# Two-layer modulated trunk with gated feed-forwards and four token mixers

A Trainium2 kernel in Tile, and a series of changes to it. Each change is traced through the code, then its result is given.

The kernel runs 320 tokens through two layers, each a feed-forward, a mixer block and a second feed-forward, with a layer norm modulated by `ada` parameters before each. `pump` streams weights on the sync queue into `raw` tiles; `split_hi` and `split_lo` turn each 1024-column unit into a high and a low float32r part, and `next_unit` keeps those splits ahead of the matmuls. Matmuls accumulate three partial products in PSUM tiles of tag `mm` (six slots), which `evac` gates and adds to the residual blocks. `acc_add` and `flush_q` gather the sums for the next norm in `accS` and `accQ`, and `ln_finish` turns them into mean and scale while reading `ada` weights. The body is traced under `tc.manual_schedule()`, and the framework derives the semaphore waits from tile accesses.

## The inputs

The reference program's inputs, by name, type and shape:

~~~text
x_prompt: float32 [1, 256, 1024]
x_sample: float32 [8, 8, 1024]
state_pool: float32 [2, 8, 15, 256]
state_sconv: float32 [2, 8, 2, 256]
state_dconv: float32 [2, 8, 30, 256]
c_prompt: float32 [1, 1024]
c_sample: float32 [8, 1024]
ln_in_g: float32 [1024]
ln_in_b: float32 [1024]
w_ada: float32 [2, 1024, 9216]
b_ada: float32 [2, 9216]
ffn1_w_gate: float32 [2, 1024, 2816]
ffn1_w_up: float32 [2, 1024, 2816]
ffn1_w_down: float32 [2, 2816, 1024]
w_in: float32 [2, 1024, 2048]
sgu_ln_g: float32 [2, 256]
sgu_ln_b: float32 [2, 256]
sgu_w: float32 [2, 4, 128, 128]
sgu_b: float32 [2, 4, 128]
pool_w: float32 [2, 4, 64, 64]
pool_scale: float32 [2, 256]
sconv_w: float32 [2, 3, 256]
dconv_w: float32 [2, 31, 256]
dconv_b: float32 [2, 256]
conv_ln_g: float32 [2, 256]
conv_ln_b: float32 [2, 256]
out_norm_g: float32 [2, 1024]
w_out: float32 [2, 1024, 1024]
ffn2_w_gate: float32 [2, 1024, 2816]
ffn2_w_up: float32 [2, 1024, 2816]
ffn2_w_down: float32 [2, 2816, 1024]
post_ln_g: float32 [2, 3, 1024]
post_ln_b: float32 [2, 3, 1024]
~~~

## The kernel

This version passes the check below. Parts that the changes do not touch are left out, as marked.

~~~python
import numpy as np
import concourse.bass as bass
import concourse.tile as tile
from concourse import mybir
F32 = mybir.dt.float32
F32R = mybir.dt.float32r
AF = mybir.ActivationFunctionType
ALU = mybir.AluOpType
PSUM = bass.MemoryType.PSUM
P = 128
DM = 1024
NK = DM // P
L = 2
DFF = 2816
NF = DFF // P
NP_ = 256
NB = 8
NT_S = 8
NS = NB * NT_S
N = NP_ + NS
ALPHA = float((2 * L) ** 0.25)
EPS = 1e-5
EPS_RMS = 1e-6
POOL_BUF = 15
WIN = (2, 4, 8, 16)
TOKB = ((0, 128), (128, 256), (192, 320))
UP = 44
DN = 22
U_FFN1 = 0
U_DN1 = UP
U_IN = UP + DN
U_OUT = U_IN + 16
U_FFN2 = U_OUT + 8
U_DN2 = U_FFN2 + UP
U_LAYER = U_DN2 + DN
RAW_BUFS = 5
SPLIT_BUFS = 6
LOOKAHEAD = 4
CH = 5
AHEAD = (2, 2, 4, 4, 7, 8, 10)
START = "aawaawaawaa"
FIRST = (4, 6, 7)
Z_PRE = (5, 6, 7, 7)
Z_POST = (5, 6, 6, 8)
ADA_LN = (4, 4, 4, 4, 4)
ADA_FFN = (12, 4, 8, 0)
ADA_IN = (8, 4)
ADA_OUT = (4, 4)
RUN = 2
LN_ADA = (3, 2, 3)
PRESUB = 3
WO_ORDER = (0, 1, 3, 2, 6, 5, 4, 7)
WO_GROUPS = (2, 1, 3, 0)
TAIL_SPLIT = (1, (0, 0, 0, 0, 1, 0, 0, 0), (0, 0, 0, 0, 0, 0, 0, 1))
MIX_SEQ = """
    pool0 hc0 xb1 up0 val vstat up1 gc0 gb0 vnorm cconv0 gc1 hc1 gb1 mean cconv1 sub sq4 ada6 ctaps0 ctaps1 cgate0
    cgate1 stat4 pow4 vgain ada2 sq2 bc4 norm swish stat2 sq3 sgu pow2 pool1 ada2 stat3 bc2 pow3 poolmm mul2 hi2
    sq1 sgate bc3 lo2 sq0 ada2 stat1 mul3 hi3 pow1 ko0 stat0 lo3 pow0 bc1 mul1 ko1 hi1 lo1 step step bc0 mul0 hi0
    ada18 ko2 lo0 ko3 ko4 ko5
""".split()
MIX_OPS = [(w.rstrip("0123456789"), int("0" + w.lstrip("abcdefghijklmnopqrstuvwxyz"))) for w in MIX_SEQ]
PE_UNIT, PE_ADA, DVE_SPLIT, DVE_TAP = 3.3, 0.99, 1.15, 0.465
DVE_COST = {"pool": 3.5, "vstat": 1.3, "vnorm": 0.1, "cconv": 0.5, "ctaps": 1.2, "cgate": 0.4, "vgain": 2.0, "sgate": 1.0,
            "mul": 0.9, "lo": 0.8, "sub": 0.8, "norm": 0.8}
def _pcols():
    cols, n = {}, 0
    def add(name, w):
        nonlocal n
        cols[name] = (n, n + w)
        n += w
    add("ln_in_g", 8)
# ... lines 72 to 86 left out
PC, PN = _pcols()
PLN = PC["b_ada0"][0]
PCHALF = PC["b_ada1"][0]
# ... lines 90 to 97 left out
ADA = ada_parts()
ADA_PIECES = []
# ... lines 100 to 104 left out
    def spread(lo, hi, n):
        runs = n // RUN
        assert n == runs * RUN
        for i in range(runs):
            u = lo + (i * (hi - lo)) // runs
            at[u] = at.get(u, 0) + RUN
# ... lines 111 to 121 left out
def ahead(u):
    return AHEAD[u] if u < len(AHEAD) else u + LOOKAHEAD + 1
class Stream:
    def __init__(self, kk):
# ... lines 126 to 154 left out
        self.keep = 0
        self.hold = False
        self.defer = False
        self.cur = None
        self.units = {}
        self.abg = []
        self.hook = None
    def pump(self):
        kk = self.kk
        while self.issued < len(self.items):
            i = self.issued
            if i >= RAW_BUFS and self.left[i - RAW_BUFS] > 0:
                break
            kind, n = self.items[i]
            t = kk.raw.tile([P, 2048], F32, tag="raw", name=f"raw{i}")
            src = kk.io["w_main"][n] if kind == "w" else kk.io["w_ada"][n]
            kk.nc.sync.dma_start(t, src)
            self.tiles[i] = t
            self.issued += 1
    def get(self, it):
        return self.tiles[self.index[it]]
    def done(self, it):
        i = self.index[it]
        self.left[i] -= 1
        if self.left[i] == 0:
            del self.tiles[i]
        self.pump()
    def split_hi(self, n):
        kk, out = self.kk, []
        while self.nsplit < min(n, self.total):
# ... lines 185 to 189 left out
            hi = kk.sp.tile([P, 1024], F32R, tag="whi", name=f"whi{s}")
            lo = kk.sp.tile([P, 1024], F32R, tag="wlo", name=f"wlo{s}")
# ... lines 192 to 195 left out
        return out
    def split_lo(self, todo):
        for it, raw, hi, lo in todo:
            self.kk.nc.vector.tensor_tensor(lo, raw, hi, op=ALU.subtract)
            self.done(it)
    def split_until(self, n):
        while self.nsplit < min(n, self.total):
            todo = self.split_hi(self.nsplit + 1)
            assert todo
            self.split_lo(todo)
    def open_budget(self, u=None):
        self.budget += 2 * self.at.pop(self.u + 1 if u is None else u, 0)
    def ada(self, n):
        for _ in range(min(n, self.budget)):
            self.kk.ada_mm(self.ada_next)
            self.ada_next += 1
            self.budget -= 1
    def next_unit(self):
# ... lines 214 to 220 left out
        self.u += 1
        todo = [] if self.hold else self.split_hi(ahead(self.u))
        if self.hook:
            self.hook(self.u % U_LAYER - U_IN, nada / 2)
        self.split_lo(todo)
        assert self.nsplit > self.u
        for _ in range(min(2, len(self.abg))):
# ... lines 228 to 230 left out
    def flush_abg(self, n):
        for _ in range(min(n, len(self.abg))):
            self.abg.pop(0)()
    def tile(self, n=1):
        if self.pos == 8:
            self.next_unit()
        assert self.pos + n <= 8
        hi, lo = self.cur
        a, b = self.pos * P, (self.pos + n) * P
        self.pos += n
        return hi[:, a:b], lo[:, a:b]
def sam(ap):
    return ap.rearrange("p (b t) -> p b t", t=NT_S)
class Kern:
    def __init__(self, tc, io, pools):
# ... lines 246 to 250 left out
        self.ada_done = set()
        self.tight = False
        self.st = Stream(self)
    def T(self, name, dt=F32):
        return self.big.tile([P, N], dt, tag="h", name=name)
    def mm(self, name, w=N):
        return self.ps.tile([P, w], F32, tag="mm", bufs=6, name=name)
    def rn(self, name):
        return self.ps.tile([P, 332], F32, tag="rn", bufs=2, name=name)
    def pc(self, name):
        a, b = PC[name]
        return self.par[:, a:b]
    def cbc(self, ap, n):
        return ap.unsqueeze(2).to_broadcast(list(ap.shape) + [n])
    def setup(self):
        nc, io = self.nc, self.io
        c = self.c
        xt = [self.sp.tile([P, DM], F32, tag="wlo", name=f"xt{b}") for b in range(3)]
        nc.sync.dma_start(xt[0], io["x"][0:128])
        nc.sync.dma_start(xt[1], io["x"][128:256])
        nc.sync.dma_start(xt[2][0:NS], io["x"][256:320])
        self.cs = c.tile([P, NK, 32], F32, name="cs")
        self.par = c.tile([P, PN], F32, name="par")
        self.ident = c.tile([P, P], F32, name="ident")
        self.sel = c.tile([P, 54], F32, name="sel")
        nc.scalar.dma_start(self.cs, io["cT"])
        nc.scalar.dma_start(self.par, io["par"])
        nc.gpsimd.dma_start(self.ident, io["ident"])
        nc.gpsimd.dma_start(self.sel, io["sel"])
        self.st.pump()
        nc.scalar.activation(self.cs, self.cs, AF.Silu)
        self.o1024 = c.tile([P, P], F32, name="o1024")
        nc.vector.memset(self.o1024, 1.0 / 1024)
        self.k1024 = self.o1024[:, 0:1]
        self.o256 = c.tile([P, P], F32, name="o256")
        nc.vector.memset(self.o256, 1.0 / 256)
        self.mhalf = c.tile([P, 3], F32, name="mhalf")
        nc.vector.memset(self.mhalf, -0.5)
        for l in range(L):
            a0 = PC[f"b_ada{l}"][0]
            v = self.par[:, a0:a0 + 72].rearrange("p (i s k) -> p i s k", s=3, k=8)[:, :, 1:3, :]
            nc.vector.tensor_scalar(v, v, 1.0, None, op0=ALU.add)
        self.ada_sb = [c.tile([P, 72, 9], F32, name=f"ada{l}") for l in range(L)]
        mv = c.tile([P, 3, 2], F32, name="mvx")
        rs = c.tile([P, 6], F32, name="rsx")
        nc.vector.memset(mv, 1.0)
        for b in range(3):
            n = P if b < 2 else NS
            bs = self.t.tile([P, 2, 6], F32, tag="bsx", bufs=2, name=f"bsx{b}")
# ... lines 300 to 302 left out
        nc.vector.tensor_scalar(rs[:, 0:3], mv[:, :, 1], EPS, None, op0=ALU.add)
        nc.gpsimd.tensor_tensor(rs[:, 3:6], rs[:, 0:3], self.mhalf, op=ALU.pow)
        for b in range(3):
            n = P if b < 2 else NS
# ... lines 307 to 313 left out
        def turn(k):
            pt = pts[k] = self.mm(f"xtp{k}", 332)
            for b in range(3):
                n = P if b < 2 else NS
                nc.tensor.transpose(pt[:, b * P:b * P + n], xt[b][:n, k * P:(k + 1) * P], self.ident[:n, :n])
        def land(k):
            z = c.tile([P, N], F32, tag="res", bufs=8, name=f"x{k}")
# ... lines 321 to 329 left out
        turn(1)
        todo = st.split_hi(1)
        self.ada_adv(2)
        land(0)
        land(1)
        self.ada_adv(3)
        for k in range(2, 6):
            turn(k)
        return zs, todo, turn, land
    def setup2(self):
        nc, c = self.nc, self.c
        self.apar = c.tile([P, PLN], F32, name="apar")
        nc.vector.tensor_scalar(self.apar, self.par[:, :PLN], ALPHA, None, op0=ALU.mult)
        pm = self.rn("bmean")
        nc.tensor.matmul(pm[:, 0:PLN], self.o1024, self.apar, start=True, stop=True)
        t = c.tile([P, PLN], F32, name="bm")
        nc.vector.tensor_copy(t, pm[:, 0:PLN])
# ... lines 347 to 352 left out
    def layer_consts(self, l):
        nc, io, c = self.nc, self.io, self.c
        self.wsT = c.tile([P, 4, P], F32, tag="wsT", name=f"wsT{l}")
        nc.sync.dma_start(self.wsT, io["wsT"][:, l])
        self.wsS = c.tile([P, 4, 64], F32, tag="wsS", name=f"wsS{l}")
        nc.sync.dma_start(self.wsS, io["wsS"][:, l])
        self.pw = c.tile([P, 2, P], F32, tag="pw", name=f"pw{l}")
        nc.sync.dma_start(self.pw, io["pw"][:, l])
        self.sgln = c.tile([P, 2, 256], F32, tag="sgln", name=f"sgln{l}")
        nc.sync.dma_start(self.sgln, io["sgln"][:, l])
        self.sgb = c.tile([P, 2, P], F32, tag="sgb", name=f"sgb{l}")
        nc.sync.dma_start(self.sgb, io["sgb"][:, l])
        if l == 0:
            self.inv = c.tile([P, 2, 17], F32, name="inv")
            nc.sync.dma_start(self.inv, io["inv"])
        nc.gpsimd.affine_select(self.wsT, self.wsT, pattern=[[0, 4], [1, P]], compare_op=ALU.is_ge,
                                fill=0.0, base=0, channel_multiplier=-1)
        nc.gpsimd.affine_select(self.wsS, self.wsS, pattern=[[0, 4], [8, 8], [1, 8]], compare_op=ALU.is_ge,
                                fill=0.0, base=64, channel_multiplier=-1)
    def ada_mm(self, h):
# ... lines 373 to 398 left out
    def ada_adv(self, stage, frm=0):
        nc = self.nc
        for e in self.pend:
            n, ps, ev, s = e
            l, part, m0, nm = ADA[n]
            ng = 2 if nm == 2 else 4
            w, nj, ne = nm // ng * P, nm // ng, 9 * ng
            sel = self.sel[:, 0:36] if ng == 4 else self.sel[:, 36:54]
            if s < frm:
                continue
            if s < 1 <= stage:
                ev = self.t.tile([P, 256], F32, tag="adev", bufs=2, name=f"adev{n}")
                nc.scalar.copy(ev[:, 0:w], ps[:, 0:w])
                e[2], e[3] = ev, 1
            if e[3] < 2 <= stage:
                for j in range(nj):
                    nc.tensor.matmul(ps[:, 256 + ne * j:256 + ne * j + ne], ev[:, j * P:(j + 1) * P], sel,
                                     start=True, stop=True)
                e[3] = 2
            if e[3] < 3 <= stage:
                m = part * 8 + m0
                a0 = PC[f"b_ada{l}"][0] + m
                o = self.ada_sb[l][:, m:m + nm, :].rearrange("p (g j) e -> p j g e", j=nj)
                b = self.par[:, a0:a0 + nm].rearrange("p (g j) -> p j g", j=nj)
                s_ = ps[:, 256:256 + ne * nj].rearrange("p (j g e) -> p j g e", j=nj, e=9)
                nc.vector.tensor_tensor(o, s_, b.unsqueeze(3).to_broadcast([P, nj, ng, 9]), op=ALU.add)
                e[3] = 3
                self.ada_done.add((l, part, m0))
        self.pend = [e for e in self.pend if e[3] < 3]
    def ada_step(self):
        for st in (3, 2, 1):
            self.ada_adv(st, st - 1)
    def modpars(self, l, i, gname, bname, ks):
# ... lines 432 to 436 left out
        if k0 == 0:
            self.A = self.t.tile([P, NK, 9], F32, tag="modA", bufs=2, name=f"A{l}{i}")
            self.B = self.t.tile([P, NK, 9], F32, tag="modB", bufs=2, name=f"B{l}{i}")
        s1 = self.t.tile([P, NK, 9], F32, tag="mods", bufs=1, name=f"s{l}{i}{k0}")
# ... lines 441 to 447 left out
    def gate(self, l, i, half):
# ... lines 449 to 452 left out
        G = self.t.tile([P, NK, 9], F32, tag="G", bufs=1, name=f"G{l}{i}")
        self.nc.vector.tensor_scalar(G, src, 0.5, None, op0=ALU.mult)
        return G
    def stat(self, S, col, srcs, w):
        n = len(srcs)
        for j, (a, b) in enumerate(TOKB):
            for i, src in enumerate(srcs):
                self.nc.tensor.matmul(S[:, col + j:col + j + 1], src[:, a:b], w, start=(i == 0), stop=(i == n - 1))
    def acc_init(self, nm):
        self.nm = nm
        self.qlast = None
        self.accS = self.t.tile([P, N], F32, tag="accS", bufs=1, name="S" + nm)
        self.accQ = self.t.tile([P, N], F32, tag="accQ", bufs=1, name="Q" + nm)
    def square(self, src, nm):
        q = self.t.tile([P, N], F32, tag="sq", bufs=2, name="sq" + nm)
        self.nc.scalar.activation(q, src, AF.Square)
        return q
    def acc_add(self, m, d):
        if m == 0:
            self.d0 = d
            self.nc.scalar.activation(self.accQ, d, AF.Square)
            return
        self.flush_q()
        self.qlast = (self.d0 if m == 1 else self.accS, d, self.square(d, f"{self.nm}{m}"))
    def flush_q(self):
        if self.qlast is not None:
            s, d, q = self.qlast
            self.nc.vector.tensor_tensor(self.accS, s, d, op=ALU.add)
            self.nc.vector.tensor_tensor(self.accQ, self.accQ, q, op=ALU.add)
            self.qlast = None
    def ln_finish(self, zs, ahead_=PRESUB):
        nc, st, nm = self.nc, self.st, self.nm
        V = nc.vector.tensor_tensor
        dl = zs[NK - 1]
        st.open_budget()
        n = ahead(st.u)
        def split(k):
            st.split_lo(st.split_hi(min(st.nsplit + k, n)))
        q7 = self.square(dl, nm + "7")
        V(self.accS, self.accS, dl, op=ALU.add)
        V(self.accQ, self.accQ, q7, op=ALU.add)
        todo = st.split_hi(min(st.nsplit + 1, n))
        rt, nt = self.rn("rb" + nm), self.rn("nb" + nm)
        v = self.t.tile([P, 9], F32, tag="lnv", bufs=2, name="v" + nm)
        S, Q = nt[:, 320:323], rt[:, 320:323]
        st.ada(LN_ADA[0])
        self.stat(S, 0, [self.accS], self.k1024)
        nc.vector.tensor_copy(v[:, 0:3], S)
        V(v[:, 6:9], v[:, 0:3], v[:, 0:3], op=ALU.mult)
        self.stat(Q, 0, [self.accQ], self.k1024)
        V(v[:, 3:6], Q, v[:, 6:9], op=ALU.subtract)
        nc.vector.tensor_scalar(v[:, 3:6], v[:, 3:6], 0.0, EPS, op0=ALU.max, op1=ALU.add)
        r = self.t.tile([P, 3], F32, tag="lnr", bufs=2, name="r" + nm)
        nc.gpsimd.tensor_tensor(r[:, 0:3], v[:, 3:6], self.mhalf, op=ALU.pow)
        st.split_lo(todo)
        self.bcast(v[:, 0:3], nt)
        for k in range(ahead_):
            V(zs[k], zs[k], nt[:, 0:N], op=ALU.subtract)
        split(1)
        st.ada(LN_ADA[1])
        self.bcast(r[:, 0:3], rt)
        self.ada_adv(1)
        split(1)
        self.ada_adv(2)
        st.ada(LN_ADA[2])
        return rt[:, 0:N], nt[:, 0:N]
    def bcast(self, r, ps):
        for j, (o, a, b) in enumerate(((0, 0, 128), (128, 0, 128), (256, 64, 128))):
            self.nc.tensor.matmul(ps[:, o:o + b - a], r[:, j:j + 1].to_broadcast([P, P]), self.ident[:, a:b],
                                  start=True, stop=True)
    def z_begin(self, zs, rb, mb, nm):
        self.zs, self.rb_, self.mb_, self.zn = zs, rb, mb, nm
        self.xhi, self.xlo = [], []
    def z_pair(self, k0, lead=False):
        nc = self.nc
        ks = (k0, k0 + 1)
        V = nc.vector.tensor_tensor
        xs, his, los = {}, {}, []
        groups = [(k0,), (k0 + 1,)] if lead else [ks]
        for k in ks:
            xs[k] = self.c.tile([P, N], F32, tag="xf", bufs=3, name=f"xf{self.zn}{k}")
            his[k] = self.c.tile([P, N], F32R, tag="xhi", bufs=8, name=f"xhi{self.zn}{k}")
        for grp in groups:
# ... lines 536 to 543 left out
            for k in grp:
                V(sam(xs[k][:, NP_:N]), sam(xs[k][:, NP_:N]), self.cbc(self.B[:, k, 1:9], NT_S), op=ALU.add)
            first = lead and grp[0] == k0
            for k in grp:
                for o in (his, xs) if first else (xs,):
                    nc.scalar.activation(o[k][:, 0:NP_], self.zs[k][:, 0:NP_], AF.Identity,
                                         scale=self.A[:, k, 0:1], bias=self.B[:, k, 0:1])
                    if first and o is his:
                        nc.scalar.copy(his[k][:, NP_:N], xs[k][:, NP_:N])
            if not first:
                for k in grp:
                    nc.scalar.copy(his[k], xs[k])
        for k in ks:
            lo = self.c.tile([P, N], F32R, tag="xlo", bufs=8, name=f"xlo{self.zn}{k}")
# ... lines 558 to 561 left out
    def z_lo(self, los):
        for lo, x, hi in los:
            self.nc.vector.tensor_tensor(lo, x, hi, op=ALU.subtract)
    def residual(self, gname, bname):
        for k in range(NK):
            z = self.zs[k]
            g0, b0 = PC[gname][0] + k, PC[bname][0] + k
            self.st.abg.append(lambda z=z, g0=g0, b0=b0: self.nc.scalar.activation(
                z, z, AF.Identity, scale=self.apar[:, g0:g0 + 1], bias=self.apar[:, b0:b0 + 1]))
        return self.zs
    def acc3(self, ps, w, x, first, last):
        (hi, lo), (xh, xl) = w, x
        mm = self.nc.tensor.matmul
        mm(ps, hi, xh, start=first, stop=False)
        mm(ps, hi, xl, start=False, stop=False)
        mm(ps, lo, xh, start=False, stop=last)
    def kouter(self, x, banks, first, last, mid=None):
        mm = self.nc.tensor.matmul
        ws = [self.st.tile() for _ in banks]
        xh, xl = x
        for w, b in zip(ws, banks):
            mm(b, w[0], xh, start=first, stop=False)
            mm(b, w[1], xh, start=False, stop=False)
        if mid:
            mid()
        for w, b in zip(ws, banks):
            mm(b, w[0], xl, start=False, stop=last)
    def xk(self, k):
        return self.xhi[k], self.xlo[k]
    def zchunk(self, nm, n, mid=None):
        st = self.st
        self.z_lo(self.z_pair(0, lead=True))
        self.ada_adv(1)
        banks = [self.mm(f"zc{nm}{i}") for i in range(n)]
        st.defer = st.hold = True
        u0 = st.u + 1
        for k in range(0, NK, 2):
            todo = st.split_hi(u0 + Z_PRE[k // 2])
            if k + 2 < NK:
                los = self.z_pair(k + 2)
                st.split_lo(todo)
                self.z_lo(los)
            else:
                st.split_lo(todo)
            st.split_until(u0 + Z_POST[k // 2])
            self.kouter(self.xk(k), banks, k == 0, False)
            if k == 2:
                st.defer = False
                self.ada_adv(3)
            if k == 4 and mid:
                mid()
            self.kouter(self.xk(k + 1), banks, False, k + 2 == NK)
        st.hold = False
        return banks
    def zchunk0(self, nm, gb, todo, turn, land):
        st = self.st
        def quarter(q):
            self.modpars(0, 0, gb[0], gb[1], (2 * q, 2 * q + 2))
            self.z_lo(self.z_pair(2 * q, lead=True))
        st.defer = True
        self.modpars(0, 0, gb[0], gb[1], (0, 2))
        los = self.z_pair(0, lead=True)
        st.split_lo(todo)
        self.z_lo(los)
        for k in range(2, 6):
# ... lines 627 to 629 left out
        def piece():
            st.ada(2)
            self.ada_adv(1)
        for q in range(4):
            if q < 3:
                piece()
            self.kouter(self.xk(2 * q), banks, q == 0, False, piece if q < 3 else None)
            if q < 3:
                self.ada_adv(3)
                quarter(q + 1)
            self.kouter(self.xk(2 * q + 1), banks, False, q == 3)
            if q < 2:
                turn(6 + q)
                land(6 + q)
            if q < 3:
                st.split_until(FIRST[q])
        st.defer = False
        st.keep = 0
        return banks
    def proj(self, p):
        for k in range(NK):
            self.acc3(p, self.st.tile(), self.xk(k), k == 0, k == NK - 1)
        return p
    def ffn(self, nm, G, gb, mid, late, first):
        nc, st = self.nc, self.st
        hs = []
        with self.tc.tile_pool(name="h" + nm, bufs=2 * NF) as self.big:
            return self.ffn_body(nm, G, gb, mid, late, first, hs)
    def ffn_body(self, nm, G, gb, mid, late, first, hs):
        nc, st = self.nc, self.st
        def glu(m, pg, pu):
            sg = self.t.tile([P, N], F32, tag="sg", bufs=2, name=f"sg{nm}{m}")
# ... lines 662 to 667 left out
            hs.append((hi, lo))
        if first:
            b = self.zchunk0(nm, gb, *first)
            self.setup2()
        else:
# ... lines 673 to 684 left out
        for m in range(NK):
# ... lines 686 to 691 left out
            for k in range(NF):
                if m == NK - 1 and k == NF // 2:
                    late()
                self.acc3(po, st.tile(), hs[k], k == 0, k == NF - 1)
# ... lines 696 to 702 left out
    def evac(self, po, G, d, m):
        nc = self.nc
        t = self.t.tile([P, N], F32, tag="sg", bufs=2, name=f"evs{self.nm}{m}")
        if m == NK - 1:
            self.flush_q()
            nc.vector.tensor_tensor(sam(t[:, NP_:N]), sam(po[:, NP_:N]), self.cbc(G[:, m, 1:9], NT_S), op=ALU.mult)
            nc.vector.scalar_tensor_tensor(d[:, 0:NP_], po[:, 0:NP_], G[:, m, 0:1], d[:, 0:NP_],
                                           op0=ALU.mult, op1=ALU.add)
            nc.vector.tensor_tensor(d[:, NP_:N], d[:, NP_:N], t[:, NP_:N], op=ALU.add)
            return
        nc.vector.tensor_tensor(sam(t[:, NP_:N]), sam(po[:, NP_:N]), self.cbc(G[:, m, 1:9], NT_S), op=ALU.mult)
        nc.scalar.activation(t[:, 0:NP_], po[:, 0:NP_], AF.Copy, scale=G[:, m, 0:1])
        self.flush_q()
        nc.vector.tensor_tensor(d, d, t, op=ALU.add)
    def rms_sq(self, nm, ys):
        out = []
        for j in range(2):
            q = self.mp.tile([P, N], F32, tag="rsq", bufs=4, name=f"sqrm{nm}{j}")
# ... lines 721 to 723 left out
    def rms_mul(self, l, grp, ys, rb):
        ong = self.pc(f"ong{l}")
        for j in range(2):
            kk = grp * 2 + j
            self.nc.vector.scalar_tensor_tensor(ys[j], ys[j], ong[:, kk:kk + 1], rb[:, 0:N], op0=ALU.mult, op1=ALU.mult)
    def rms_hi(self, l, grp, ys):
        res = []
        for j in range(2):
            if self.win_left:
                hi = self.mp.tile([P, N], F32R, tag="mhi", bufs=4, name=f"mh{l}{grp}{j}")
                lo = self.mp.tile([P, N], F32R, tag="mlo", bufs=4, name=f"ml{l}{grp}{j}")
            else:
                hi = self.c.tile([P, N], F32R, tag="xhi", bufs=8, name=f"mh{l}{grp}{j}")
                lo = self.c.tile([P, N], F32R, tag="xlo", bufs=8, name=f"ml{l}{grp}{j}")
# ... lines 738 to 740 left out
    def rms_lo(self, ys, res):
        for j in range(2):
            self.nc.vector.tensor_tensor(res[j][1], ys[j], res[j][0], op=ALU.subtract)
    def mixers(self, l, gb, G, late):
        with self.tc.tile_pool(name=f"mix{l}", bufs=1) as self.mp:
            return self.mix_body(l, gb, G, late)
    def mix_body(self, l, gb, G, late):
        nc, st, io, tp, mp = self.nc, self.st, self.io, self.t, self.mp
        nm = f"m{l}"
        par = self.par
        outs = []
        V = nc.vector
        def Y(name):
            return mp.tile([P, N], F32, tag="y", bufs=8, name=name)
        eD, cD, eB, eBs, eC, eCs = [], [], [], [], [], []
        for j in range(2):
            a = mp.tile([P, 286], F32, name=f"eD{l}{j}")
            b = mp.tile([P, 40, 38], F32, tag="cD", bufs=2, name=f"cD{l}{j}")
            nc.gpsimd.memset(a[:, 0:30], 0.0)
            nc.gpsimd.dma_start(b[:, 32:40, 0:30], io["pre_d"][:, l, j])
            eD.append(a)
            cD.append(b)
        for j in range(2):
            for lst, lss, w, nme in ((eB, eBs, 15, "b"), (eC, eCs, 2, "c")):
                a = mp.tile([P, w + NP_], F32, name=f"e{nme}{l}{j}")
                b = mp.tile([P, NB, w + 8], F32, name=f"es{nme}{l}{j}")
                nc.gpsimd.memset(a[:, 0:w], 0.0)
                nc.gpsimd.dma_start(b[:, :, 0:w], io["pre_" + nme][:, l, j])
                lst.append(a)
                lss.append(b)
        def sig_table():
            t = mp.tile([P, 1], F32, name=f"sgt{l}")
            nc.scalar.activation(t, self.mhalf[:, 0:1], AF.Sigmoid)
        banks = self.zchunk(nm, CH, sig_table)
        ga, gg = banks[0:2], banks[2:4]
        w0 = PC[f"dcw{l}"][0]
        b0 = PC[f"dcb{l}"][0]
        aD = [mp.tile([P, N], F32, name=f"aD{l}{j}") for j in range(2)]
        sgs = []
        for j in range(2):
            sg = tp.tile([P, N], F32, tag="sg", bufs=2, name=f"sgm{l}{j}")
            nc.scalar.activation(sg, gg[j], AF.Sigmoid)
            sgs.append(sg)
        for j in range(2):
            V.tensor_tensor(eD[j][:, 30:286], ga[j][:, 0:NP_], sgs[j][:, 0:NP_], op=ALU.mult)
# ... lines 786 to 793 left out
        def dtap(i, j):
            o = aD[j].rearrange("p (c t) -> p c t", t=8)
            wv = par[:, w0 + 2 * i + j:w0 + 2 * i + j + 1]
            return lambda: V.scalar_tensor_tensor(o, cD[j][:, :, i:i + 8], wv, o, op0=ALU.mult, op1=ALU.add)
        taps = [dtap(i, j) for i in range(1, 31) for j in range(2)]
        self.credit = 1.5
        def hook(u, nada):
            self.credit = min(self.credit, 1.0) + PE_UNIT + PE_ADA * nada - DVE_SPLIT
            while taps and self.credit > 0.0:
                taps.pop(0)()
                self.credit -= DVE_TAP
        st.hook = hook
        def bcopy(j, px):
            nc.scalar.copy(eB[j][:, 15:271], px[:, 0:NP_])
            nc.scalar.copy(eBs[j][:, :, 15:23], sam(px[:, NP_:N]))
            outs.append((io["o_bp"][l, j], eB[j][:, 256:271]))
            outs.append((io["o_bs"][l, j], eBs[j][:, :, 8:23]))
        yA, yB, yC, pl, gu, mix, vs = [], [], [], [], [], {}, {}
        def pool(j):
# ... lines 813 to 815 left out
            sp = [mp.tile([P, 271], F32, tag="sp", bufs=2, name=f"s{i}p{l}{j}") for i in range(2)]
            ss = [mp.tile([P, NB, 23], F32, tag="ss", bufs=2, name=f"s{i}s{l}{j}") for i in range(2)]
# ... lines 818 to 834 left out
        def pool_mm():
            for jj in range(2):
                pb = self.mm(f"pb{l}{jj}")
                nc.tensor.matmul(pb, self.pw[:, jj, :], pl[jj], start=True, stop=True)
                yb = pl[jj]
                a = PC[f"psc{l}"][0] + jj
# ... lines 841 to 843 left out
        mv = tp.tile([P, 3, 2], F32, tag="mv", bufs=1, name=f"mv{l}")
        rv = tp.tile([P, 9], F32, tag="rv", bufs=1, name=f"rva{l}")
        def value():
            pv = [self.mm(f"pv{l}{b}", 256) for b in range(3)]
            for k in range(NK):
                hi, lo = st.tile(2)
                for b, (s, e) in enumerate(TOKB):
                    f, la = k == 0, k == NK - 1
                    nc.tensor.matmul(pv[b], self.xhi[k][:, s:e], hi, start=f, stop=False)
                    nc.tensor.matmul(pv[b], self.xhi[k][:, s:e], lo, start=False, stop=False)
                    nc.tensor.matmul(pv[b], self.xlo[k][:, s:e], hi, start=False, stop=la)
            for b in range(3):
                v = mp.tile([P, 256], F32, name=f"v{l}{b}")
                nc.scalar.activation(v, pv[b], AF.Gelu)
                vb.append(v)
        def up(j):
            pu = self.proj(self.mm(f"u{l}{j}"))
            g = Y(f"gu{l}{j}")
            nc.scalar.activation(g, pu, AF.Gelu)
            gu.append(g)
        def v_stat():
            for b in range(3):
                bs = tp.tile([P, 6], F32, tag="bs", bufs=3, name=f"bs{l}{b}")
                V.bn_stats(bs, vb[b])
                V.bn_aggr(mv[:, b, :], bs)
            V.tensor_scalar(rv[:, 0:3], mv[:, :, 1], EPS, None, op0=ALU.add)
            nc.gpsimd.tensor_tensor(rv[:, 3:6], rv[:, 0:3], self.mhalf, op=ALU.pow)
        def v_norm():
            V.scalar_tensor_tensor(rv[:, 6:9], mv[:, :, 0], -1.0, rv[:, 3:6], op0=ALU.mult, op1=ALU.mult)
            for b in range(3):
                nc.scalar.activation(vb[b], vb[b], AF.Identity, scale=rv[:, 3 + b:4 + b], bias=rv[:, 6 + b:7 + b])
        def v_gain():
            for i, op in ((0, ALU.mult), (1, ALU.add)):
                for b in range(3):
                    V.tensor_tensor(vb[b], vb[b], self.sgln[:, i, :], op=op)
            outs.append((io["o_vp"][l], vb[1]))
            outs.append((io["o_vs"][l], vb[2][64:128, :]))
        pts = []
        def spatial():
            for jj in range(2):
                pt = self.mm(f"pm{l}{jj}")
                for hh in range(2):
                    h = 2 * jj + hh
                    o = pt[64 * hh:64 * hh + 64]
                    for cc in range(2):
                        nc.tensor.matmul(o[:, cc * P:(cc + 1) * P], vb[cc][:, h * 64:(h + 1) * 64],
                                         self.wsT[:, h, :], start=True, stop=True)
                    nc.tensor.matmul(o[:, NP_:N], vb[2][64:128, h * 64:(h + 1) * 64],
                                     self.wsS[64:128, h, :], start=True, stop=True)
                pts.append(pt)
        def spatial_gate():
            for jj, pt in enumerate(pts):
                y = tp.tile([P, N], F32, tag="sg", bufs=2, name=f"yA{l}{jj}")
# ... lines 897 to 905 left out
        def cgin(j):
            pgc = self.proj(self.mm(f"gc{l}{j}"))
            g = tp.tile([P, N], F32, tag="sg", bufs=2, name=f"gcs{l}{j}")
            nc.scalar.copy(g, pgc)
            gcs.append(g)
        def chin(j):
            phc.append(self.proj(self.mm(f"hc{l}{j}")))
        def cbin(j):
            p = self.proj(self.mm(f"gb{l}{j}"))
            g = Y(f"gbs{l}{j}")
            nc.scalar.copy(g, p)
            pgb.append(g)
# ... lines 918 to 928 left out
        def ctaps(j):
            e, es, y = eC[j], eCs[j], yC[j]
            for i in (1, 2):
                wv = par[:, s0 + 2 * i + j:s0 + 2 * i + j + 1]
                for o, s in ((y[:, 0:NP_], e[:, i:i + NP_]), (sam(y[:, NP_:N]), es[:, :, i:i + 8])):
                    V.scalar_tensor_tensor(o, s, wv, o, op0=ALU.mult, op1=ALU.add)
        def cgate(j):
            V.tensor_tensor(yC[j], yC[j], pgb[j], op=ALU.mult)
# ... lines 937 to 943 left out
        def mx(k):
            return mix[WO_GROUPS[k // 2]][k % 2]
        def ko(k):
            if k == 0:
                banks.extend(self.mm(f"wo{l}{m}") for m in range(CH))
                self.tight = True
            self.kouter(mx(k), banks, k == 0, False)
        def mean(_):
            while taps:
                taps.pop(0)()
            rr[5] = self.rn(f"cmn{l}")
            for j in range(2):
                nc.tensor.matmul(rr[5][:, 0:N], self.o256, aD[j], start=(j == 0), stop=(j == 1))
        def sub(_):
            for j in range(2):
                V.tensor_tensor(aD[j], aD[j], rr[5][:, 0:N], op=ALU.subtract)
        def sq(grp):
            qs[grp] = self.rms_sq(f"{l}{grp}", ys[grp])
        def stat(grp):
            rr[grp] = self.rn(f"rr{l}{grp}")
            self.stat(rr[grp][:, 320:323], 0, qs[grp], self.o256[:, 0:1])
        def pw_(grp):
            v = rv_[grp] = tp.tile([P, 6], F32, tag="rmv", bufs=4, name=f"rv{l}{grp}")
            V.tensor_scalar(v[:, 0:3], rr[grp][:, 320:323], EPS if grp == 4 else EPS_RMS, None, op0=ALU.add)
            nc.gpsimd.tensor_tensor(v[:, 3:6], v[:, 0:3], self.mhalf, op=ALU.pow)
        def bc(grp):
            self.bcast(rv_[grp][:, 3:6], rr[grp])
        def mul(grp):
            self.rms_mul(l, grp, ys[grp], rr[grp])
        def hi(grp):
            mix[grp] = self.rms_hi(l, grp, ys[grp])
        def lo(grp):
            self.rms_lo(ys[grp], mix[grp])
        def norm(_):
            for j in range(2):
                V.tensor_tensor(aD[j], aD[j], rr[4][:, 0:N], op=ALU.mult)
        def swish(_):
            for j in range(2):
                g0, b0 = PC[f"clg{l}"][0] + j, PC[f"clb{l}"][0] + j
                nc.scalar.activation(aD[j], aD[j], AF.Silu, scale=par[:, g0:g0 + 1], bias=par[:, b0:b0 + 1])
        def ada(n):
            for _ in range(n):
                self.ada_step()
                st.ada(1)
# ... lines 988 to 996 left out
        def taps_(n):
            for _ in range(min(n, len(taps))):
                taps.pop(0)()
                self.credit -= DVE_TAP
        ops = {"xb": win(lambda _: bcopy(1, self.proj(self.mm(f"xb{l}1")))), "val": win(lambda _: value()), "up": win(up),
# ... lines 1002 to 1005 left out
               "sgate": lambda _: spatial_gate(), "ko": ko, "ada": ada, "step": lambda _: self.ada_step()}
        for nme, arg in MIX_OPS:
            ops[nme](arg)
            self.credit -= DVE_COST.get(nme, 0.0)
        st.ada(999)
        self.tight = False
        st.keep = 0
        self.ada_adv(3)
        Gt = G()
        self.acc_init(nm)
        st.flush_abg(99)
        st.hook = None
        st.hold = True
        def split(n):
            st.split_until(min(st.nsplit + n, ahead(st.u) + 1))
        split(TAIL_SPLIT[0])
        late()
        for i, m in enumerate(WO_ORDER):
            po = banks[m] if m < CH else self.mm(f"wo{l}{m}")
            for k in range(6 if m < CH else 0, NK):
                self.acc3(po, st.tile(), mx(k), k == 0, k == NK - 1)
            split(TAIL_SPLIT[1][i])
            self.evac(po, Gt, xs[m], m)
            if m < NK - 1:
                self.acc_add(m, xs[m])
            split(TAIL_SPLIT[2][i])
            if i == 2:
                for dst, src in outs:
                    nc.sync.dma_start(dst, src)
        mix.clear()
        st.hold = False
        return xs
    def run(self):
        nc = self.nc
        xs, *rest = self.setup()
        gname, bname = "ln_in_g", "ln_in_b"
        for l in range(L):
            def late(l=l, i=1):
                self.ada_adv(3)
                if i < 3:
                    self.modpars(l, i, f"pg{l}{i - 1}", f"pb{l}{i - 1}", (0, NK))
                elif l + 1 < L:
                    self.modpars(l + 1, 0, f"pg{l}2", f"pb{l}2", (0, NK))
            if l == 0:
                self.z_begin(xs, None, None, "f0")
            else:
                self.z_begin(xs, *self.ln_finish(xs), f"f{l}")
            xs = self.ffn(f"f{l}", lambda: self.gate(l, 0, True), (gname, bname),
                          lambda: self.layer_consts(l), late, rest if l == 0 else None)
            gname, bname = f"pg{l}0", f"pb{l}0"
            self.z_begin(xs, *self.ln_finish(xs), f"m{l}")
            xs = self.mixers(l, (gname, bname), lambda: self.gate(l, 1, False), lambda: late(i=2))
            gname, bname = f"pg{l}1", f"pb{l}1"
            self.z_begin(xs, *self.ln_finish(xs), f"h{l}")
            xs = self.ffn(f"h{l}", lambda: self.gate(l, 2, True), (gname, bname), lambda: None,
                          lambda: late(i=3), None)
            gname, bname = f"pg{l}2", f"pb{l}2"
        rb, mb = self.ln_finish(xs, 4)
        for i, d in enumerate(xs):
# ... lines 1065 to 1068 left out
            else:
                nc.scalar.activation(d, d, AF.Identity, scale=g, bias=b)
            nc.sync.dma_start(self.io["yT"][:, i, :], d)
            if i + 4 < NK:
                nc.vector.tensor_tensor(xs[i + 4], xs[i + 4], mb, op=ALU.subtract)
def tile_trunk(tc, io):
    with tc.tile_pool(name="raw", bufs=RAW_BUFS) as raw, \
         tc.tile_pool(name="sp", bufs=SPLIT_BUFS) as sp, \
         tc.tile_pool(name="c", bufs=1) as c, \
         tc.tile_pool(name="t", bufs=1) as t, \
         tc.tile_pool(name="ps", bufs=1, space=PSUM) as ps:
        with tc.manual_schedule():
            Kern(tc, io, (raw, sp, c, t, ps)).run()
def _tiles(w):
    k, m = w.shape
    return w.reshape(k // P, P, m // P, P).transpose(0, 2, 1, 3)
# ... lines 1085 to 1095 left out
def _mix_tiles(wi, wo):
# ... lines 1097 to 1100 left out
    at = {"xb": 4, "val": 2, "up": 0, "gc": 8, "hc": 10, "gb": 6}
    for nme, j in MIX_OPS:
        if nme in at:
            for k in range(NK):
                out += [i[k, at[nme] + q] for q in ((0, 1) if nme == "val" else (j,))]
    ks = [2 * g + j for g in WO_GROUPS for j in range(2)]
    for k in ks[:6]:
        out += [o[k, m] for m in range(CH)]
    for m in WO_ORDER:
        out += [o[k, m] for k in (ks[6:] if m < CH else ks)]
    return out
def _layout(a):
# ... lines 1113 to 1138 left out
    def put(name, v):
        s, e = PC[name]
        par[:, s:e] = v.reshape(e - s, P).T
# ... lines 1142 to 1155 left out
    io["par"] = par
    io["ident"] = np.eye(P, dtype=f32)
    sel = np.zeros((P, 54), f32)
    for g in range(4):
        for j in range(9):
            sel[32 * g + j, 9 * g + j] = 1.0
            sel[32 * g + j, 36 + 9 * (g % 2) + j] = 1.0
    io["sel"] = sel
    inv = np.zeros((P, 2, 17), f32)
    pos = np.arange(17)
# ... lines 1166 to 1182 left out
    io["sgb"] = np.repeat(sb.transpose(2, 0, 1, 3), 64, axis=0)
    for nme, key, w in (("d", "state_dconv", 30), ("b", "state_pool", 15), ("c", "state_sconv", 2)):
        s = a[key].reshape(L, NB, w, 2, P)
        io["pre_" + nme] = s.transpose(4, 0, 3, 1, 2)
    return {k: np.ascontiguousarray(v) for k, v in io.items()}
_OUTS = {
    "yT": (P, NK, N),
    "o_vp": (L, P, 256),
    "o_vs": (L, NS, 256),
    "o_bp": (L, 2, P, 15),
    "o_bs": (L, 2, P, NB, 15),
    "o_cp": (L, 2, P, 2),
    "o_cs": (L, 2, P, NB, 2),
    "o_dp": (L, 2, P, 30),
    "o_ds": (L, 2, P, NB, 30),
}
def kernel(**inputs):
    import concourse.bacc as _bacc
    from concourse.bass_utils import run_bass_kernel_spmd as _run
    arrays = _layout({k: np.asarray(v) for k, v in inputs.items()})
    nc = _bacc.Bacc("TRN2", target_bir_lowering=False, num_devices=1)
    io = {}
    for name, v in arrays.items():
        io[name] = nc.dram_tensor("in_" + name, v.shape, mybir.dt.from_np(v.dtype), kind="ExternalInput").ap()
    for name, s in _OUTS.items():
        io[name] = nc.dram_tensor("out_" + name, s, F32, kind="ExternalOutput").ap()
    with tile.TileContext(nc) as tc:
        tile_trunk(tc, io)
    r = _run(nc, [{"in_" + k: v for k, v in arrays.items()}], core_ids=[0]).results[0]
    g = {k: np.asarray(r["out_" + k]) for k in _OUTS}
    y = g["yT"].transpose(1, 0, 2).reshape(DM, N).T
    def stp(v, w):
        return np.ascontiguousarray(v.reshape(L, DM // 4, w).transpose(0, 2, 1))[:, None]
    def sts(v, w):
        return np.ascontiguousarray(v.reshape(L, DM // 4, NB, w).transpose(0, 2, 3, 1))
    return (
        np.ascontiguousarray(y[:NP_]).reshape(1, NP_, DM),
        np.ascontiguousarray(y[NP_:]).reshape(NB, NT_S, DM),
# ... lines 1221 to 1227 left out
~~~

## The check

Each version is built for the chip and then run in the instruction-level simulator with its race detector on. The run must end, and the outputs must be finite and agree with the reference within bounds. A version can fail by a data race (a PSUM bank conflict among them), a semaphore race, a deadlock, NaN or inf, wrong values, a read of memory that it has not written, or a refusal by the build. The simulator fills memory that was never written with NaN and refuses most reads of bytes that still belong to an earlier tile. Tile gives a tile its slot at its first write; tiles of one tag take their slots in the order in which the code first writes them, while other ready work may be reordered; a deadlock over slots is found when the kernel is built.

## Change 1, to the kernel above

This one passes the check and is taken as given; some later changes start from it.

~~~diff
--- before.py
+++ after.py
@@ -33,7 +33,7 @@
 U_FFN2 = U_OUT + 8
 U_DN2 = U_FFN2 + UP
 U_LAYER = U_DN2 + DN
-RAW_BUFS = 5
+RAW_BUFS = 6
 SPLIT_BUFS = 6
 LOOKAHEAD = 4
 CH = 5
@@ -51,7 +51,7 @@
 PRESUB = 3
 WO_ORDER = (0, 1, 3, 2, 6, 5, 4, 7)
 WO_GROUPS = (2, 1, 3, 0)
-TAIL_SPLIT = (1, (0, 0, 0, 0, 1, 0, 0, 0), (0, 0, 0, 0, 0, 0, 0, 1))
+TAIL_SPLIT = (1, (0, 0, 0, 0, 2, 1, 0, 0))
 MIX_SEQ = """
     pool0 hc0 xb1 up0 val vstat up1 gc0 gb0 vnorm cconv0 gc1 hc1 gb1 mean cconv1 sub sq4 ada6 ctaps0 ctaps1 cgate0
     cgate1 stat4 pow4 vgain ada2 sq2 bc4 norm swish stat2 sq3 sgu pow2 pool1 ada2 stat3 bc2 pow3 poolmm mul2 hi2
@@ -275,8 +275,8 @@
         self.sel = c.tile([P, 54], F32, name="sel")
         nc.scalar.dma_start(self.cs, io["cT"])
         nc.scalar.dma_start(self.par, io["par"])
-        nc.gpsimd.dma_start(self.ident, io["ident"])
-        nc.gpsimd.dma_start(self.sel, io["sel"])
+        nc.scalar.dma_start(self.ident, io["ident"])
+        nc.scalar.dma_start(self.sel, io["sel"])
         self.st.pump()
         nc.scalar.activation(self.cs, self.cs, AF.Silu)
         self.o1024 = c.tile([P, P], F32, name="o1024")
@@ -504,11 +504,10 @@
         nc.vector.tensor_scalar(v[:, 3:6], v[:, 3:6], 0.0, EPS, op0=ALU.max, op1=ALU.add)
         r = self.t.tile([P, 3], F32, tag="lnr", bufs=2, name="r" + nm)
         nc.gpsimd.tensor_tensor(r[:, 0:3], v[:, 3:6], self.mhalf, op=ALU.pow)
-        st.split_lo(todo)
         self.bcast(v[:, 0:3], nt)
         for k in range(ahead_):
             V(zs[k], zs[k], nt[:, 0:N], op=ALU.subtract)
-        split(1)
+        st.split_lo(todo)
         st.ada(LN_ADA[1])
         self.bcast(r[:, 0:3], rt)
         self.ada_adv(1)
@@ -757,7 +756,7 @@
             a = mp.tile([P, 286], F32, name=f"eD{l}{j}")
             b = mp.tile([P, 40, 38], F32, tag="cD", bufs=2, name=f"cD{l}{j}")
             nc.gpsimd.memset(a[:, 0:30], 0.0)
-            nc.gpsimd.dma_start(b[:, 32:40, 0:30], io["pre_d"][:, l, j])
+            nc.sync.dma_start(b[:, 32:40, 0:30], io["pre_d"][:, l, j])
             eD.append(a)
             cD.append(b)
         for j in range(2):
@@ -765,7 +764,7 @@
                 a = mp.tile([P, w + NP_], F32, name=f"e{nme}{l}{j}")
                 b = mp.tile([P, NB, w + 8], F32, name=f"es{nme}{l}{j}")
                 nc.gpsimd.memset(a[:, 0:w], 0.0)
-                nc.gpsimd.dma_start(b[:, :, 0:w], io["pre_" + nme][:, l, j])
+                nc.sync.dma_start(b[:, :, 0:w], io["pre_" + nme][:, l, j])
                 lst.append(a)
                 lss.append(b)
         def sig_table():
@@ -1028,7 +1027,6 @@
             self.evac(po, Gt, xs[m], m)
             if m < NK - 1:
                 self.acc_add(m, xs[m])
-            split(TAIL_SPLIT[2][i])
             if i == 2:
                 for dst, src in outs:
                     nc.sync.dma_start(dst, src)
@@ -1200,7 +1198,7 @@
     import concourse.bacc as _bacc
     from concourse.bass_utils import run_bass_kernel_spmd as _run
     arrays = _layout({k: np.asarray(v) for k, v in inputs.items()})
-    nc = _bacc.Bacc("TRN2", target_bir_lowering=False, num_devices=1)
+    nc = _bacc.Bacc("TRN2", target_bir_lowering=False, num_devices=1, dynamic_dma_scratch_size=1024)
     io = {}
     for name, v in arrays.items():
         io[name] = nc.dram_tensor("in_" + name, v.shape, mybir.dt.from_np(v.dtype), kind="ExternalInput").ap()
~~~

## Change 2, on top of change 1

~~~diff
--- before.py
+++ after.py
@@ -49,9 +49,9 @@
 RUN = 2
 LN_ADA = (3, 2, 3)
 PRESUB = 3
-WO_ORDER = (0, 1, 3, 2, 6, 5, 4, 7)
+WO_ORDER = (0, 5, 1, 2, 6, 3, 4, 7)
 WO_GROUPS = (2, 1, 3, 0)
-TAIL_SPLIT = (1, (0, 0, 0, 0, 2, 1, 0, 0))
+TAIL_SPLIT = (1, (0, 1, 0, 1, 0, 0, 0, 0))
 MIX_SEQ = """
     pool0 hc0 xb1 up0 val vstat up1 gc0 gb0 vnorm cconv0 gc1 hc1 gb1 mean cconv1 sub sq4 ada6 ctaps0 ctaps1 cgate0
     cgate1 stat4 pow4 vgain ada2 sq2 bc4 norm swish stat2 sq3 sgu pow2 pool1 ada2 stat3 bc2 pow3 poolmm mul2 hi2
@@ -469,11 +469,12 @@
         return q
     def acc_add(self, m, d):
         if m == 0:
-            self.d0 = d
+            self.d0, self.first = d, True
             self.nc.scalar.activation(self.accQ, d, AF.Square)
             return
         self.flush_q()
-        self.qlast = (self.d0 if m == 1 else self.accS, d, self.square(d, f"{self.nm}{m}"))
+        self.qlast = (self.d0 if self.first else self.accS, d, self.square(d, f"{self.nm}{m}"))
+        self.first = False
     def flush_q(self):
         if self.qlast is not None:
             s, d, q = self.qlast
~~~

The change reorders `WO_ORDER`, moves the tail's splits in `TAIL_SPLIT`, and makes `acc_add` choose its first addend by a `self.first` flag instead of `m == 1`. Two things are to be checked: whether `accS` is written before it is read and sums each output block once, and whether the `po` tile for `m = 5` can take an `mm` slot while the five `banks` are live.

`WO_ORDER` starts with 0, where `acc_add` sets `self.d0, self.first = d, True` and writes `accQ`. Block 5 queues `(self.d0, d, q)` and clears the flag. The flush inside `evac` for block 1 executes `accS = d0 + d5`, the first access to `accS`, and it is a write. Blocks 1, 2, 6, 3 and 4 queue `(self.accS, d, q)`; the `evac` of block 7 flushes block 4, and `ln_finish` adds `dl`. Each of the eight blocks enters once. In a feed-forward, with m ascending from 0, the flag is true exactly at m = 1.

The tag `mm` has `bufs=6` and `banks` holds `CH` = 5 of them. Block 5 is visited second, after `evac` of block 0 has been written, so four banks still await evacuation and `po` is the fifth live output. Any slot it waits for is released by reads already written, which depend only on earlier matmuls. When blocks 6 and 7 ask for a tile, more banks have been evacuated, so no wait closes a circle. Counted from the layer's `U_OUT` unit, the moved splits leave `nsplit` at +11, above the tail's last unit +7, and units through +10 are finished before the first `st.ada` and +11 before the second, as in the kernel above.

Verdict: it passes the check.

Result: the version passed the check.

## Change 3, to the kernel above

~~~diff
--- before.py
+++ after.py
@@ -1028,7 +1028,6 @@
             self.evac(po, Gt, xs[m], m)
             if m < NK - 1:
                 self.acc_add(m, xs[m])
-            split(TAIL_SPLIT[2][i])
             if i == 2:
                 for dst, src in outs:
                     nc.sync.dma_start(dst, src)
~~~

The change removes the call `split(TAIL_SPLIT[2][i])` that followed `evac` and `acc_add` for each output block in the mixer tail. Two things are to be checked: whether `nsplit` stays above `u` at every `next_unit` through the following `zchunk`, and whether every `raw` tile that `ada_mm` reads in the next `ln_finish` has by then been issued by `pump`.

`TAIL_SPLIT[2]` is zero except for a 1 after block 7, so the removed call split one unit. Call the layer's `U_OUT` unit U. The tail begins at u = U+3 with `nsplit` = U+8; `split(1)` and the split at block 6 raise it to U+10, above the tail's last u, U+7. In `ln_finish`, n is U+12: `todo` takes U+10 and the following `split(1)` takes U+11, so `nsplit` leaves at U+12 as it did with the call. In `zchunk`, u0 is U+8 and at most six `mm` banks exist, so the four pairs end no later than u0+1, u0+2, u0+4 and u0+5, under `Z_POST`'s u0+5, u0+6, u0+6 and u0+8.

A raw tile of 2048 columns holds two units, and `U_OUT` = 82 and `U_LAYER` = 156 are even. Unit U+10 is thus a first half: finishing it leaves `left` at 1, and `pump` still breaks on `> 0`. The first `st.ada` therefore sees the same issued tiles. Before the second, both U+10 and U+11 are finished, the same units as with the call.

Verdict: it passes the check.

Result: the version passed the check.

## Change 4, on top of change 1

~~~diff
--- before.py
+++ after.py
@@ -49,9 +49,9 @@
 RUN = 2
 LN_ADA = (3, 2, 3)
 PRESUB = 3
-WO_ORDER = (0, 1, 3, 2, 6, 5, 4, 7)
+WO_ORDER = (0, 5, 1, 2, 6, 3, 4, 7)
 WO_GROUPS = (2, 1, 3, 0)
-TAIL_SPLIT = (1, (0, 0, 0, 0, 2, 1, 0, 0))
+TAIL_SPLIT = (1, (0, 1, 0, 1, 0, 0, 0, 0))
 MIX_SEQ = """
     pool0 hc0 xb1 up0 val vstat up1 gc0 gb0 vnorm cconv0 gc1 hc1 gb1 mean cconv1 sub sq4 ada6 ctaps0 ctaps1 cgate0
     cgate1 stat4 pow4 vgain ada2 sq2 bc4 norm swish stat2 sq3 sgu pow2 pool1 ada2 stat3 bc2 pow3 poolmm mul2 hi2
~~~

The change reorders `WO_ORDER` so that block 5 comes second and block 3 sixth, and moves the tail's splits in `TAIL_SPLIT` to the second and fourth blocks. Two things are to be checked: whether `nsplit` stays above `u` at each `next_unit` while `hold` is set, and whether `acc_add` under this order writes `accS` before reading it and sums each block once.

Call the layer's `U_OUT` unit U. The tail starts at u = U+3 with `nsplit` = U+8, and `split(1)` makes it U+9. Block 0 uses the last two tiles of U+3 and block 5 all of U+4, after which one unit gives U+10; after block 2, at u = U+5, another gives U+11. Block 7 ends at U+7, so `nsplit` stays above u while `hold` is set.

`acc_add` still picks its addend by `self.d0 if m == 1 else self.accS`. Block 0 writes only `accQ`. Block 5 comes next with m = 5, so `qlast` is `(self.accS, d, q)`, and the flush in `evac` of block 1 runs `tensor_tensor(self.accS, s, d, op=ALU.add)` with s being `accS` itself. Nothing has written this `accS` since `acc_init`; with `bufs=1` its bytes still belong to the preceding feed-forward's sum.

A second fault follows: block 1 queues `d0`, and its flush overwrites `accS` with `d0 + d1`, losing block 5 and spoiling the mean on a chip too. That flush comes one block later, so the unwritten read is met first.

Verdict: it reads memory that it has not written, or goes out of bounds.

Result: the version read memory that it had not written, or went out of bounds.

~~~text
RuntimeError: Attempt to read data for sbuf tensor Sm0_4114 (id: 540) accessed memory that's potentially conflicting with
  - Sf0_2068 (line 464, 
~~~
